# A change to a kernel

A Trainium2 kernel in Tile for eight cores. Each change is traced through the code before it is run; then its result is given, and at the end why.

## The inputs

From the reference program:

~~~python
D_MODEL = 1024
BATCH = 1
SEQ = 256
DEPTH = 2
N_MIXERS = 2
N_CONV_LAYERS = (DEPTH + N_MIXERS - 1) // N_MIXERS
N_ATTN_LAYERS = DEPTH // N_MIXERS
CONV_WIDTH = 3
N_HEADS = 16
N_KV_HEADS = 4
HEAD_DIM = D_MODEL // N_HEADS
GROUP = N_HEADS // N_KV_HEADS
WINDOW = 128
BLOCK = 128
NEG_INF = -1e30
N_BUCKETS = 32
MAX_DISTANCE = 128
PEER_HEADS = 8
N_KEYS = 128
N_EXPERTS = N_KEYS * N_KEYS
PEER_TOPK = 16
QUERY_DIM = 256
SUB_DIM = QUERY_DIM // 2
PEER_CHUNK = 128
RMS_EPS = 1e-6
kernel_name = "hybrid_conv_swa_peer_encoder"
_drawn_inputs = setup_float32
def setup_float32(seed: int = 0) -> dict:
    key = jax.random.key(0)
    ks = jax.random.split(key, 20)
    D = D_MODEL
    nrm = lambda k, shape, scale: jax.random.normal(k, shape, jnp.float32) * scale
    qkv_cols = (N_HEADS + 2 * N_KV_HEADS) * HEAD_DIM
    return {
        "x": nrm(ks[0], (BATCH, SEQ, D), 1.0),
        "conv_norm_g": 1.0 + nrm(ks[1], (N_CONV_LAYERS, D), 0.02),
        "conv_w_in": nrm(ks[2], (N_CONV_LAYERS, D, 3 * D), D ** -0.5),
        "conv_w": nrm(ks[3], (N_CONV_LAYERS, CONV_WIDTH, D), CONV_WIDTH ** -0.5),
        "conv_w_out": nrm(ks[4], (N_CONV_LAYERS, D, D), D ** -0.5),
        "attn_norm_g": 1.0 + nrm(ks[5], (N_ATTN_LAYERS, D), 0.02),
        "attn_w_qkv": nrm(ks[6], (N_ATTN_LAYERS, D, qkv_cols), D ** -0.5),
        "attn_sink": nrm(ks[7], (N_ATTN_LAYERS, N_HEADS), 0.5),
        "attn_w_o": nrm(ks[8], (N_ATTN_LAYERS, N_HEADS * HEAD_DIM, D), (N_HEADS * HEAD_DIM) ** -0.5),
        "rel_bias": nrm(ks[9], (N_BUCKETS, N_HEADS), 0.1),
        "ffn_norm_g": 1.0 + nrm(ks[10], (DEPTH, D), 0.02),
        "peer_w_q": nrm(ks[11], (DEPTH, D, PEER_HEADS * QUERY_DIM), D ** -0.5),
        "peer_subkeys": nrm(ks[12], (DEPTH, PEER_HEADS, 2, N_KEYS, SUB_DIM), SUB_DIM ** -0.5),
        "peer_u": nrm(ks[13], (DEPTH, N_EXPERTS, D), D ** -0.5),
        "peer_v": nrm(ks[14], (DEPTH, N_EXPERTS, D), D ** -0.5),
        "final_norm_g": 1.0 + nrm(ks[15], (D,), 0.02),
    }
def setup_float32(seed=0):
    import zlib
    import numpy as np
    out = dict(_drawn_inputs(seed))
    spreads = {}
    factors = {'attn_norm_g': 8.0,
     'attn_sink': 8.0,
     'rel_bias': 7.997,
     'ffn_norm_g': 8.0,
     'peer_w_q': 3.693,
     'peer_subkeys': 3.701,
     'peer_u': 4.061,
     'peer_v': 3.651,
     'final_norm_g': 2.877}
    for name, (base, spread) in spreads.items():
        noise = np.random.default_rng([zlib.crc32(name.encode()), seed]).standard_normal(out[name].shape)
        drawn = base * np.exp(spread * noise) if base else spread * noise
        out[name] = __import__('jax').numpy.asarray(drawn.astype(out[name].dtype))
    for name, factor in factors.items():
        out[name] = (out[name] * factor).astype(out[name].dtype)
    return out
def setup_inputs():
    return {k: jnp.asarray(v).astype(jnp.bfloat16) for k, v in setup_float32(0).items()}
~~~

## The kernel

This version passes the check below. Parts that the changes do not touch are left out, as marked.

~~~python
import numpy as np
import ml_dtypes
import concourse.bass as bass
from concourse import mybir
from concourse.kernels.custom_comms import mesh
F32 = mybir.dt.float32
F16 = mybir.dt.float16
BF = mybir.dt.bfloat16
U32 = mybir.dt.uint32
I32 = mybir.dt.int32
A = mybir.AluOpType
AF = mybir.ActivationFunctionType
AX = mybir.AxisListType.X
RG = [list(range(8))]
EIGHT = ("core_a", "core_b", "hbm")
EPS = 1e-6
NEG = -3.0e38
NC = 0.703952253
LAM = 4.0 / NC**6
DEPTH = 4
GROUPS_P = ((0, 4), (4, 8))
BUCKET_STARTS = [0, 1, 2, 3, 4, 5, 6, 7, 8, 12, 16, 23, 32, 46, 64, 91]
def input_shard_spec():
    return {
        "conv_w": (None, None, EIGHT),
        "rel_bias": (None, EIGHT),
        "attn_sink": (None, EIGHT),
        "peer_u": (None, EIGHT, None),
        "peer_v": (None, EIGHT, None),
    }
def bias_onehot():
    t = np.zeros((33, 512), np.float32)
    for u in range(511):
        rel = u - 255
        n = abs(rel)
        if n > 128:
            t[32, u] = -8e30
            continue
        b = max(k for k in range(16) if BUCKET_STARTS[k] <= n)
        t[b + (16 if rel > 0 else 0), u] = 8.0
    return t.astype(ml_dtypes.bfloat16)
def kernel(tc, ins, outs):
    nc = tc.nc
    V, S, P, T = nc.vector, nc.scalar, nc.gpsimd, nc.tensor
# ... lines 45 to 47 left out
    with stack:
        cp = stack.enter_context(tc.sbuf_pool(name="const", bufs=1))
        wp = stack.enter_context(tc.sbuf_pool(name="wts", bufs=1))
        ap_ = stack.enter_context(tc.sbuf_pool(name="act", bufs=1))
        sp = stack.enter_context(tc.sbuf_pool(name="small", bufs=1))
        ps = stack.enter_context(tc.psum_pool(name="psum", bufs=2))
        dp = stack.enter_context(tc.tile_pool(name="dram", bufs=1, space=bass.MemoryType.DRAM))
        pid = nc.sync.partition_id()
        sync_dep = mybir.DependencyInfo(mybir.DependencyClass.Sync, mybir.DependencyReason.DATA)
        order_dep = mybir.DependencyInfo(mybir.DependencyClass.NoSync, mybir.DependencyReason.SCHED_ONLY)
        chain = []
        def order(inst, prev):
            if prev is not None:
                tc.add_manual_dep(inst.ins, prev.ins.name, order_dep, reason="stream order")
            return inst
        def bulk(dst, src, depth=DEPTH):
            d = nc.sync.dma_start(out=dst, in_=src)
            if len(chain) >= depth:
                tc.add_manual_dep(d.ins, chain[-depth].ins.name, sync_dep, reason="bulk load pacing")
            chain.append(d)
        xnat = ap_.tile([128, 2, 1024], BF, name="xnat", tag="gsnd")
        for a in range(2):
            nc.sync.dma_start(out=xnat[:, a, :], in_=ins["x"][0, 128 * a : 128 * a + 128, :])
        grow = cp.tile([43, 128], BF, name="grow")
        gconv = cp.tile([11, 128], BF, name="gconv")
        warm = cp.tile([128, 2], F32, name="warm")
# ... lines 74 to 77 left out
        w_in = wp.tile([128, 8, 3, 128], BF, name="w_in", tag="w_a")
# ... lines 79 to 83 left out
        xown = ap_.tile([32, 1024], BF, name="xown", tag="xa")
# ... lines 85 to 88 left out
        rbx = cp.tile([33, 2], BF, name="rbx")
        V.memset(rbx[:], 1.0)
        nc.sync.dma_start(out=rbx[0:32, :], in_=ins["rel_bias"][:, :])
        ohb = sp.tile([33, 512], BF, name="ohb", tag="scs")
        nc.sync.dma_start(out=ohb[:], in_=nc.inline_tensor(bias_onehot(), name="bias_onehot")[:, :])
        snk = cp.tile([128, 2], BF, name="snk")
        nc.sync.dma_start(out=snk[:], in_=ins["attn_sink"][:, :].to_broadcast([128, 2]))
        io_i = cp.tile([128, 128], I32, name="io_i")
        P.iota(io_i[:], pattern=[[1, 128]], base=0, channel_multiplier=0)
        io_p = cp.tile([128, 1], I32, name="io_p")
        P.iota(io_p[:], pattern=[[0, 1]], base=0, channel_multiplier=1)
        io_f = cp.tile([128, 128], F32, name="io_f")
        V.tensor_copy(io_f[:], io_i[:])
        io_pf = cp.tile([128, 1], F32, name="io_pf")
        V.tensor_copy(io_pf[:], io_p[:])
        idf = cp.tile([128, 128], F32, name="idf")
        V.tensor_scalar(idf[:], io_f[:], io_pf[:, 0:1], None, A.is_equal)
        io_r = cp.tile([128, 1], F32, name="io_r")
        V.tensor_scalar(io_r[:], io_pf[:], -1.0, 127.0, A.mult, A.add)
        idr = cp.tile([128, 128], BF, name="idr")
        V.tensor_scalar(idr[:], io_f[:], io_r[:, 0:1], None, A.is_equal)
        idb = cp.tile([128, 128], BF, name="idb")
        V.tensor_copy(idb[:], idf[:])
        idh = cp.tile([128, 128], F16, name="idh")
        V.tensor_copy(idh[:], idf[:])
        ones = cp.tile([128, 128], F32, name="ones")
        V.memset(ones[:], LAM / 1024)
        epst = cp.tile([128, 32], F32, name="epst")
        V.memset(epst[:], 8 * EPS)
        iorep = cp.tile([128, 128, 8], F16, name="iorep")
        io16 = cp.tile([128, 16, 32], F16, name="io16")
        P.tensor_copy(io16[:], io_f[:, 0:16].unsqueeze(2).to_broadcast([128, 16, 32]))
        P.tensor_copy(iorep[:], io_f[:, :].unsqueeze(2).to_broadcast([128, 128, 8]))
        gall = cp.tile([128, 48], F32, name="gall")
        gps = ps.tile([128, 48], BF, name="gps", tag="mm")
        T.transpose(gps[:, 0:11], gconv[:, :], idb[0:11, 0:11])
        V.tensor_copy(gall[:, 32:43], gps[:, 0:11])
        g_conv, g_ffn, g_attn, g_fin, cw = gall[:, 32:40], (gall[:, 0:8], gall[:, 8:16]), gall[:, 16:24], gall[:, 24:32], gall[:, 40:43]
        def newton(dst, m, n, np_=128):
            ii = sp.tile([np_, n], I32, name="nw_i", tag=f"nwi{n}")
            V.tensor_scalar(ii[:].bitcast(U32), m.bitcast(U32), 1, None, A.logical_shift_right)
            y = sp.tile([np_, n], I32, name="nw_y", tag=f"nwy{n}")
            V.tensor_scalar(y[:], ii[:], -1.0, float(0x5F1FFFF9), A.mult, A.add)
            yf = y[:].bitcast(F32)
            t = sp.tile([np_, n], F32, name="nw_t", tag=f"nwt{n}")
            y1 = sp.tile([np_, n], F32, name="nw_y1", tag=f"nwy1{n}")
            V.tensor_tensor(t[:], yf, yf, A.mult)
            V.tensor_tensor(t[:], t[:], m, A.mult)
            V.scalar_tensor_tensor(y1[:], t[:], 2.38924456, yf, A.subtract, A.mult)
            V.tensor_tensor(t[:], y1[:], y1[:], A.mult)
            V.tensor_tensor(t[:], t[:], m, A.mult)
            return V.scalar_tensor_tensor(dst, t[:], 3.0 / (NC * NC), y1[:], A.subtract, A.mult)
        xh = ap_.tile([128, 2, 8, 256], F16, name="xh", tag="ah")
        for half in range(2):
            tp = ps.tile([128, 4, 256], BF, name="tp", tag="tr")
            for kk in range(4):
                k = half * 4 + kk
                for a in range(2):
                    T.transpose(tp[:, kk, a * 128 : a * 128 + 128], xnat[:, a, k * 128 : k * 128 + 128], idb[:])
            for kk in range(4):
                k = half * 4 + kk
                act_last = S.activation(xh[:, 0, k, :], tp[:, kk, :], AF.Copy, scale=g_conv[:, k : k + 1])
                dve_last = V.scalar_tensor_tensor(xh[:, 1, k, :], tp[:, kk, :], g_conv[:, k : k + 1], xh[:, 0, k, :], A.mult, A.subtract)
        ss = cp.tile([128, 2], F32, name="ss")
        junk = sp.tile([128, 2, 1024], BF, name="junk", tag="eq")
        for a in range(2):
            if a == 0:
                order(S.activation(junk[:, 0], xnat[:, a, :], AF.Square, accum_out=ss[:, a : a + 1]), act_last)
            else:
                dve_last = order(V.scalar_tensor_tensor(junk[:, 1], xnat[:, a, :], 1.0, xnat[:, a, :], A.mult, A.mult, accum_out=ss[:, a : a + 1]), dve_last)
        msA = cp.tile([128, 2], F32, name="msA")
        order(V.tensor_scalar(msA[:], ss[:], LAM / 1024, LAM * EPS, A.mult, A.add), dve_last)
        rsA = cp.tile([128, 2], F32, name="rsA")
        nw_last = newton(rsA[:], msA[:], 2)
        rb_ps = ps.tile([128, 512], F32, name="rb_ps", tag="mm")
        for a in range(2):
            rsb = sp.tile([128, 128], F32, name="rsb")
            V.tensor_copy(rsb[:], rsA[:, a : a + 1].to_broadcast([128, 128]))
            T.matmul(rb_ps[:, a * 128 : a * 128 + 128], rsb[:], idf[:], start=True, stop=True)
        phA = ap_.tile([128, 1794], F32, name="phA", tag="grcv")
        RB, cv, gb, yv, RB2, zc = (phA[:, 256 * j : 256 * j + 256] for j in range(6))
        zp = phA[:, 1536:1794]
        V.tensor_copy(RB, rb_ps[:, 0:256])
        V.memset(zp[:, 0:1], 0.0)
        V.memset(zp[:, 257:258], 0.0)
        V.tensor_tensor(RB2, RB, RB, A.mult)
        gp = {}
        pe_last = None
        for g in (1, 2, 0):
            gp[g] = ps.tile([128, 256], F32, name=f"gp{g}", tag="acc", bufs=4)
            for k in range(8):
                for hl in range(2):
                    pe_last = T.matmul(gp[g][:], w_in[:, k, g, :], xh[:, hl, k, :], start=(k == 0 and hl == 0), stop=(k == 7 and hl == 1))
            if g == 1:
                S.copy(zc, gp[1][:])
            elif g == 2:
                order(V.tensor_tensor(zc, gp[2][:], zc, A.mult), nw_last)
                V.tensor_tensor(zp[:, 1:257], zc, RB2, A.mult)
                V.tensor_scalar(cv, zp[:, 1:257], cw[:, 1:2], None, A.mult)
                V.scalar_tensor_tensor(cv, zp[:, 0:256], cw[:, 0:1], cv, A.mult, A.add)
                V.scalar_tensor_tensor(cv, zp[:, 2:258], cw[:, 2:3], cv, A.mult, A.add)
            else:
                V.tensor_tensor(gb, gp[0][:], RB, A.mult)
                V.tensor_tensor(yv, gb, cv, A.mult)
        snd = ap_.tile([128, 8, 2, 32], F16, name="sp_snd")
        yvv = yv.rearrange("p (s t) -> p s t", t=32)
        V.tensor_copy(snd[:, :, 0, :], yvv)
        dve_last = V.tensor_tensor(snd[:, :, 1, :], yvv, snd[:, :, 0, :], A.subtract)
        x0T = ap_.tile([128, 8, 32], F32, name="x0T", tag="xr", bufs=2)
        xo_ps = ps.tile([128, 8, 32], BF, name="xo_ps", tag="mm")
        for k in range(8):
            order(T.transpose(xo_ps[:, k, :], xown[:, k * 128 : k * 128 + 128], idb[0:32, 0:32]), pe_last)
        order(V.tensor_copy(x0T[:], xo_ps[:]), dve_last)
        order(T.transpose(gps[:, 16:48], grow[0:32, :], idb[0:32, 0:32]), pe_last)
        order(V.tensor_copy(gall[:, 0:32], gps[:, 16:48]), dve_last)
        snf = cp.tile([128, 2, 2], F32, name="snf")
        order(V.tensor_copy(snf[:], snk[:].unsqueeze(2).to_broadcast([128, 2, 2])), dve_last)
        nsnf = cp.tile([128, 2, 2], F32, name="nsnf")
        order(V.tensor_scalar(nsnf[:], snf[:], -1.0, None, A.mult), dve_last)
        tb_ps = ps.tile([2, 512], F32, name="tb_ps", tag="mm")
        T.matmul(tb_ps[:], rbx[:], ohb[:], start=True, stop=True)
        tb = sp.tile([2, 512], BF, name="tb", tag="eq")
        order(V.tensor_copy(tb[:], tb_ps[:]), dve_last)
        def a2a_tok(snd):
            rcv = ap_.tile([128, 8, 64], F16, name="sp_rcv")
            mesh.tile_mesh_alltoall_device(tc, rcv[:], snd[:].rearrange("p s h t -> p s (h t)"), replica_groups=RG)
            return rcv
        def proj_out(rcv, w, resid, name, prev):
            xt = ap_.tile([128, 8, 32], F32, name=name, tag="xr", bufs=2)
            for g0, g1 in GROUPS_P:
                po = ps.tile([128, 4, 64], F32, name="po", tag="mm")
# ... lines 220 to 228 left out
        class Norm:
            def __init__(self, xt, gamma, t0, w, eng=None, rows=False):
                self.rows = rows
                self.eng = eng or V
                self.xt, self.gamma, self.t0, self.w = xt, gamma, t0, w
                self.sm = ps.tile([128, 32], F32, name="sm_ps", tag="mm")
                self.xg = sp.tile([128, 8, w], F32, name="xg", tag="xg")
                self.sq = sp.tile([128, 8, w], F32, name="sq", tag="sq")
                self.red = sp.tile([128, 2, w], F32, name="red", tag="red")
                self.add_stat(epst[:, 0:w], True, False)
                self.rstd = sp.tile([128, w], F32, name="rstd", tag="rstd")
            def add_stat(self, v, start, stop):
                if self.rows:
                    return T.matmul(self.sm[0 : self.w, 0:1], v, ones[:, 0:1], start=start, stop=stop)
                return T.matmul(self.sm[:, 0 : self.w], ones[:], v, start=start, stop=stop)
            def feed(self, j, g0, g1, prev=None):
                x = self.xt[:, g0:g1, self.t0 : self.t0 + self.w]
                w = self.w
                V.tensor_tensor(self.sq[:, g0:g1], x, x, A.mult)
                V.tensor_reduce(self.red[:, j, :], self.sq[:, g0:g1].rearrange("p k t -> p t k"), AX, A.add)
                m = order(self.add_stat(self.red[:, j, :], False, j == 1), prev)
                self.eng.tensor_tensor(self.xg[:, g0:g1], x, self.gamma[:, g0:g1].unsqueeze(2).to_broadcast([128, g1 - g0, w]), A.mult)
                if j == 1 and not self.rows:
                    newton(self.rstd[:], self.sm[:, 0:w], w)
                return m
            def rb(self):
                return self.rstd[:].unsqueeze(1).to_broadcast([128, 8, self.w])
        def split_x(nm, xs, npass):
            h0, nh = nm.t0 // 16, nm.w // 16
            vw = lambda a: a.rearrange("p k (h t) -> p h k t", t=16)
            rb = nm.rstd[:].rearrange("p (h t) -> p h t", t=16).unsqueeze(2).to_broadcast([128, nh, 8, 16])
            xg = vw(nm.xg[:])
            hs = slice(h0, h0 + nh)
            V.tensor_tensor(xs[:, hs, 0], xg, rb, A.mult)
            if npass == 2:
                xn = sp.tile([128, nh, 8, 16], F32, name="xn", tag="xn")
                V.tensor_tensor(xn[:], xg, rb, A.mult)
                V.tensor_tensor(xs[:, hs, 1], xn[:], xs[:, hs, 0], A.subtract)
        def new_xs(npass):
            return ap_.tile([128, 2, npass, 8, 16], F16, name=f"xs{npass}")
        def new_xa(npass):
            return ap_.tile([128, 2, 8, npass, 8, 16], F16, name="xa", tag="xa")
        def gather_all(xs, npass):
            xr = ap_.tile([128, 8, 2, npass, 8, 16], F16, name="xa", tag="xa")
            mesh.tile_mesh_allgather_device(
                tc, xr[:].rearrange("p r a h k t -> p r (a h k t)"), xs[:].rearrange("p a h k t -> p (a h k t)"), "R p f -> S p R f", replica_groups=RG
            )
            return xr[:].rearrange("p r a h k t -> p a r h k t")
        def gather_x(xs, xa, hf):
            mesh.tile_mesh_allgather_device(
                tc, xa[:, hf].rearrange("p r h k t -> p r (h k t)"), xs[:, hf].rearrange("p h k t -> p (h k t)"), "R p f -> S p R f", replica_groups=RG
            )
        rcv = a2a_tok(snd)
        w_o = wp.tile([128, 8, 1024], BF, name="w_o0", tag="w_o")
        for k in range(8):
            bulk(w_o[:, k, :], ins["conv_w_out"][0, k * 128 : k * 128 + 128, :])
        def load_sk(l):
            skn = wp.tile([128, 2, 8, 128], BF, name="skn", tag="skT")
            flat = ins["peer_subkeys"][l].rearrange("h q (a b) d -> (h q a) (b d)", b=8)
            for a in range(2):
                bulk(skn[:, a].rearrange("p b d -> p (b d)"), flat[a * 128 : a * 128 + 128, :])
            return skn
        def load_wq(l):
            wq = wp.tile([128, 8, 2048], BF, name="wq", tag="wq")
            for k in range(8):
                for c in range(0, 2048, 1024):
                    bulk(wq[:, k, c : c + 1024], ins["peer_w_q"][l, k * 128 : k * 128 + 128, c : c + 1024])
            return wq
        def prep_sk(skn, prev=None):
            skT = skn[:].rearrange("p a b d -> p (a b) d")
            for a in range(2):
                tp = ps.tile([128, 8, 128], BF, name="tps", tag="tr")
                for b in range(8):
                    order(T.transpose(tp[:, b, :], skn[:, a, b, :], idb[:]), prev)
                S.copy(
                    skT[:, a * 8 : a * 8 + 8, :].rearrange("p m (a b) -> p m a b", b=8),
                    tp[:].rearrange("p b (m a) -> p m a b", m=8),
                )
            return skT
        def new_u():
            return [wp.tile([128, 8, 8, 128], BF, name=f"uT{j}", tag=f"uT{j}") for j in range(2)]
        def load_u(uT, l, i0, i1):
            for i in range(i0, i1):
                bulk(uT[i // 8][:, i % 8].rearrange("p k e -> p (k e)"), ins["peer_u"][l, i * 128 : i * 128 + 128, :], DEPTH if l == 0 else 2)
        def prep_u(uT, i0, i1, engines, prev=None):
            last = prev
            for i in range(i0, i1):
                blk = uT[i // 8][:, i % 8]
                tp = ps.tile([128, 8, 128], BF, name="tpu", tag="tr")
                for k in range(8):
                    m = T.transpose(tp[:, k, :], blk[:, k, :], idb[:])
                    if k == 0:
                        order(m, last)
                last = m
                if engines[i % len(engines)] == "a":
                    S.copy(blk, tp[:])
                else:
                    V.tensor_copy(blk, tp[:])
            return last
        def load_v(l):
            vt = wp.tile([128, 16, 1024], BF, name="vt", tag="vt")
            for i in range(16):
                bulk(vt[:, i, :], ins["peer_v"][l, i * 128 : i * 128 + 128, :], DEPTH if l == 0 else 2)
            return vt
        def peer(xt, xs, xa, l, wts, ublocks, early, gamma_next, done):
            skn, wq, uT, vt = wts
            npass = 2 if l == 0 else 1
            ge = ap_.tile([128, 16, 2, 128], F32 if npass == 2 else F16, name="ge", tag="ge")
            def expert_h(i2):
                prep_u(uT, max(2 * i2, ublocks), 2 * i2 + 2, "a")
                hp = ps.tile([128, 2, 256], F32, name="hp", tag="acc", bufs=4)
                for ii in range(2):
                    i = 2 * i2 + ii
                    for k in range(8):
                        for hl in range(npass):
                            mm = T.matmul(
                                hp[:, ii, :], uT[i // 8][:, i % 8, k, :], xa[:, :, :, hl, k, :],
                                start=(k == 0 and hl == 0), stop=(k == 7 and hl == npass - 1),
                            )
                return mm, S.activation(ge[:, 2 * i2 : 2 * i2 + 2].rearrange("p i h t -> p i (h t)"), hp[:], AF.Gelu)
# ... lines 349 to 352 left out
            W = 32 * npass
            qp = [ps.tile([128, 8, W], F32, name=f"qp{b}", tag="mm") for b in range(2)]
            qs = sp.tile([128, 16, npass, 32], F16, name="qs", tag=f"qs{npass}", bufs=1)
            half = lambda a: a.rearrange("p m (h t) -> p m h t", t=16)
            for b in range(2):
# ... lines 358 to 366 left out
                else:
                    qv = qp[b][:].rearrange("p m (h l t) -> p m h l t", h=2, l=2)
                    qlo = sp.tile([128, 8, 32], F32, name="qlo", tag="sq")
                    S.copy(half(qlo[:]), qv[:, :, :, 1, :])
                    qf = sp.tile([128, 8, 32], F32, name="qf", tag="xn")
# ... lines 372 to 374 left out
            sc = ps.tile([128, 2, 2, 128], F32, name="sc", tag="mm")
# ... lines 376 to 384 left out
            scs = sp.tile([128, 2, 2, 128], F32, name="scs")
# ... lines 386 to 388 left out
            sv = sp.tile([128, 2, 2, 16], F32, name="sv")
            si = sp.tile([128, 2, 2, 16], U32, name="si")
            for hh in range(2):
                for pp in range(2):
                    s_ = scs[:, hh, pp, :]
                    s2 = sp.tile([128, 128], F32, name="s2")
                    V.max(sv[:, hh, pp, 0:8], s_)
                    V.match_replace(s2[:], sv[:, hh, pp, 0:8], s_, NEG)
                    V.max(sv[:, hh, pp, 8:16], s2[:])
                    V.max_index(si[:, hh, pp, 0:8], sv[:, hh, pp, 0:8], s_)
                    V.max_index(si[:, hh, pp, 8:16], sv[:, hh, pp, 8:16], s2[:])
            sir = sp.tile([128, 2, 16, 2, 16], F16, name="sir")
            for pp in range(2):
                P.tensor_copy(sir[:, pp], si[:, :, pp, :].rearrange("p h a -> p a h").unsqueeze(3).to_broadcast([128, 16, 2, 16]))
            tv = sp.tile([128, 2, 16], F32, name="tv")
            po = sp.tile([128, 2, 16], U32, name="pos")
            for hh in range(2):
                cand = sp.tile([128, 16, 16], F32, name="cand", tag="sq")
                V.tensor_tensor(
                    cand[:], sv[:, hh, 0, :].unsqueeze(2).to_broadcast([128, 16, 16]),
                    sv[:, hh, 1, :].unsqueeze(1).to_broadcast([128, 16, 16]), A.add,
                )
                cf = cand[:].rearrange("p a b -> p (a b)")
                c2 = sp.tile([128, 256], F32, name="c2", tag="xn")
                V.max(tv[:, hh, 0:8], cf)
                V.match_replace(c2[:], tv[:, hh, 0:8], cf, NEG)
                V.max(tv[:, hh, 8:16], c2[:])
                V.max_index(po[:, hh, 0:8], tv[:, hh, 0:8], cf)
                V.max_index(po[:, hh, 8:16], tv[:, hh, 8:16], c2[:])
            sel = sp.tile([128, 3, 32], F16, name="sel")
            te = sp.tile([128, 2, 16], F32, name="te")
            V.tensor_tensor(te[:], tv[:], tv[:, :, 0:1].to_broadcast([128, 2, 16]), A.subtract)
            ee = sp.tile([128, 2, 16], F32, name="ee")
            S.activation(te[:], te[:], AF.Tanh, scale=0.5)
            V.tensor_scalar(ee[:], te[:], -1.0, 1.0, A.mult, A.add)
            V.reciprocal(ee[:], ee[:])
            V.scalar_tensor_tensor(ee[:], te[:], 1.0, ee[:], A.add, A.mult)
            pa = sp.tile([128, 2, 32], U32, name="pa")
            pv = po[:].rearrange("p a b -> p (a b)")
            V.tensor_scalar(pa[:, 0, :], pv, 4, None, A.logical_shift_right)
            V.tensor_scalar(pa[:, 1, :], pv, 15, None, A.bitwise_and)
            paf = sp.tile([128, 2, 32], F16, name="paf")
            V.tensor_copy(paf[:], pa[:])
            eq = sp.tile([128, 2, 16, 32], F16, name="eq")
            for pp in range(2):
                V.tensor_tensor(eq[:, pp], paf[:, pp, :].unsqueeze(1).to_broadcast([128, 16, 32]), io16[:], A.is_equal)
            V.tensor_tensor(eq[:], eq[:], sir[:].rearrange("p q a h k -> p q a (h k)"), A.mult)
            for w in (8, 4, 2):
                V.tensor_tensor(eq[:, :, 0:w], eq[:, :, 0:w], eq[:, :, w : 2 * w], A.add)
            V.tensor_tensor(sel[:, 0:2, :], eq[:, :, 0], eq[:, :, 1], A.add)
            zs = sp.tile([128, 2], F32, name="zs")
            V.tensor_reduce(zs[:], ee[:], AX, A.add)
            rz = sp.tile([128, 2], F32, name="rz")
            V.reciprocal(rz[:], zs[:])
            V.tensor_tensor(sel[:, 2, :].rearrange("p (h k) -> p h k", h=2), ee[:], rz[:].unsqueeze(2).to_broadcast([128, 2, 16]), A.mult)
            selh = sp.tile([128, 3, 32], F16, name="selh")
            V.transpose(selh[:].rearrange("p a b -> p (a b)"), sel[:].rearrange("p a b -> p (a b)"))
            oh = ap_.tile([128, 2, 2, 128, 8], F16, name="oh", tag="ah")
            gsnd = ap_.tile([128, 2, 128, 16], F16, name="gsnd", tag="gsnd")
            grcv = ap_.tile([128, 2, 8, 256], F16, name="grcv", tag="grcv")
            for c in range(4):
                t0, t1 = c * 8, c * 8 + 8
                bc = lambda q: selh[:, q, t0:t1].unsqueeze(1).to_broadcast([128, 128, 8])
                ohi, ohj = oh[:, c % 2, 0], oh[:, c % 2, 1]
                V.tensor_tensor(ohi, iorep[:], bc(0), A.is_equal)
                V.tensor_tensor(ohj, iorep[:], bc(1), A.is_equal)
                V.tensor_tensor(ohi, ohi, bc(2), A.mult)
                for c2_ in range(2):
                    gps_ = ps.tile([128, 4, 128], F32, name="gps_", tag="mm")
                    for tt in range(4):
                        t = 4 * c2_ + tt
                        T.matmul(gps_[:, tt, :], ohj[:, :, t], ohi[:, :, t], start=True, stop=True)
                    tb0 = (t0 + 4 * c2_) % 16
                    S.copy(gsnd[:, c // 2, :, tb0 : tb0 + 4], gps_[:].rearrange("p t i -> p i t"))
                if c % 2 == 1:
                    hf = c // 2
# ... lines 465 to 471 left out
            ah = ap_.tile([128, 2, 16, 128], F16, name="ah", tag="ah")
            odt = F32 if npass == 2 else F16
            osn = ap_.tile([128, 2, 2, 512], odt, name="osn", tag="ge")
            orc = ap_.tile([128, 2, 2, 9, 64], odt, name="orc", tag="gsnd")
# ... lines 476 to 478 left out
            xo = ap_.tile([128, 8, 32], F32, name=f"xpeer{l}", tag="xr", bufs=2)
# ... lines 480 to 486 left out
            for hf in range(2):
                nm = Norm(xo, gamma_next, 16 * hf, 16, rows=(l == 1))
                for j, (g0, g1) in enumerate(GROUPS_P):
                    vp = ps.tile([128, 4, 128], F32, name="vp", tag="acc", bufs=4)
                    for db in range(g0, g1):
                        for i in range(16):
                            last = mm = T.matmul(vp[:, db - g0, :], vt[:, i, db * 128 : db * 128 + 128], ah[:, hf, i, :], start=(i == 0), stop=(i == 15))
                            if hf == 1 and db == 4 and i == 0:
                                order(mm, sm0)
                    piece = osn[:, hf, j].rearrange("p (s k t) -> p s k t", s=8, t=16)
                    rpiece = orc[:, hf, j, 0:8]
                    src = vp[:].rearrange("p k (s t) -> p s k t", t=16)
                    if hf == 1 and j == 1 and l == 0:
                        S.copy(piece[:, :, 0:2], src[:, :, 0:2])
                        V.tensor_copy(piece[:, :, 2:4], src[:, :, 2:4])
                    else:
                        S.copy(piece, src)
                    mesh.tile_mesh_alltoall_device(tc, rpiece, piece.rearrange("p s k t -> p s (k t)"), replica_groups=RG)
                    if hf == 1 and j == 0:
                        done(0, nm0, None)
                    if hf == 1 and j == 1:
                        last = done(-1, nm0, last)
                    tsl = slice(16 * hf, 16 * hf + 16)
                    V.tensor_reduce(xo[:, g0:g1, tsl], orc[:, hf, j].rearrange("p r (k t) -> p k t r", t=16), AX, A.add)
                    m = nm.feed(j, g0, g1, last if hf == 1 and j == 1 else None)
                nm0, sm0 = nm, m
            return xo, done(1, nm, m)
        uT = new_u()
        load_u(uT, 0, 0, 16)
        wq = load_wq(0)
        skn = load_sk(0)
        pe_last = prep_u(uT, 0, 5, "a", pe_last)
        vt = load_v(0)
        tbd = dp.tile([2, 512], BF, name="tbd")
        nc.sync.dma_start(out=tbd[:, :], in_=tb[:])
        bt = cp.tile([128, 2, 2, 256], BF, name="bt")
        for q in range(2):
            base = tbd[:, :]
            src = bass.AP(base.tensor, base.offset + 128 - 128 * q, [[1, 128], [512, 2], [1, 256]])
            nc.sync.dma_start(out=bt[:, :, q, :], in_=src)
        x1, pe_last = proj_out(rcv, w_o, x0T, "x1", pe_last)
        xs = new_xs(2)
        nm = Norm(x1, g_ffn[0], 0, 32, P)
        nm.feed(0, 0, 4)
        pe_last = nm.feed(1, 4, 8)
        split_x(nm, xs, 2)
        xa = gather_all(xs, 2)
        prep_u(uT, 5, 10, "a", pe_last)
        xs_a = new_xs(2)
        xa_a = [None]
        def after0(hf, nm, last):
            if hf < 0:
                gather_x(xs_a, xa_a[0], 0)
                return prep_u(uT1, 0, 4, "a", last)
            if hf == 0:
                xa_a[0] = new_xa(2)
            split_x(nm, xs_a, 2)
            if hf == 1:
                gather_x(xs_a, xa_a[0], 1)
            return last
        w_a = wp.tile([128, 8, 320], BF, name="w_a", tag="w_a")
# ... lines 548 to 556 left out
        w_o1 = wp.tile([128, 8, 1024], BF, name="w_o1", tag="w_o")
        for k in range(8):
            bulk(w_o1[:, k, :], ins["attn_w_o"][0, k * 128 : k * 128 + 128, :])
        skn1 = load_sk(1)
        wq1 = load_wq(1)
        uT1 = new_u()
        load_u(uT1, 1, 0, 16)
        x2, pe_last = peer(x1, xs, xa, 0, (skn, wq, uT, vt), 10, 4, g_attn, after0)
        vt1 = load_v(1)
        xa = xa_a[0]
        qk_ps = ps.tile([128, 2, 256], F32, name="qk_ps", tag="mm")
        vT_ps = ps.tile([64, 256], F32, name="vT_ps", tag="mm")
        qT = ap_.tile([128, 256], F32, name="qT")
        kT = ap_.tile([128, 256], F32, name="kT")
        vT = ap_.tile([64, 256], F16, name="vT")
        nat = lambda a, hf: a.rearrange("p (r h t) -> p h r t", h=2, t=16)[:, hf]
        rt = lambda a: a.rearrange("p (r t) -> p r t", t=16)
        def project(hf, dst, c0, c1, prev=None):
            for k in range(8):
                for hl in range(2):
                    m = T.matmul(dst, w_a[:, k, c0:c1], xa[:, hf, :, hl, k, :], start=(k == 0 and hl == 0), stop=(k == 7 and hl == 1))
                    if k == 0 and hl == 0:
                        order(m, prev)
            return m
        cs = [slice(128 * hf, 128 * hf + 128) for hf in range(2)]
        pe_last = project(0, qk_ps[:, 0, cs[0]], 0, 128, pe_last)
        S.copy(nat(qT[:], 0), rt(qk_ps[:, 0, cs[0]]))
        pe_last = project(0, qk_ps[:, 1, cs[0]], 128, 256, pe_last)
        V.tensor_copy(nat(kT[:], 0), rt(qk_ps[:, 1, cs[0]]))
        pe_last = project(0, vT_ps[:, cs[0]], 256, 320, pe_last)
        V.tensor_copy(nat(vT[:], 0), rt(vT_ps[:, cs[0]]))
        pe_last = prep_u(uT1, 4, 5, "a", pe_last)
        pe_last = project(1, qk_ps[:, 1, cs[1]], 128, 256, pe_last)
        V.tensor_copy(nat(kT[:], 1), rt(qk_ps[:, 1, cs[1]]))
        pe_last = project(1, qk_ps[:, 0, cs[1]], 0, 128, pe_last)
        S.copy(nat(qT[:], 1), rt(qk_ps[:, 0, cs[1]]))
        mx = ap_.tile([128, 2, 2], F32, name="mx")
        nmx = ap_.tile([128, 2, 2], F32, name="nmx")
        rsum = ap_.tile([128, 2, 2], F32, name="rsum")
        pe = ap_.tile([128, 2, 2, 256], F16, name="pe", tag="grcv")
        lg = [ps.tile([128, 2, 256], F32, name=f"lg{h}", tag="acc", bufs=4) for h in range(2)]
        for h in range(2):
            for q in range(2):
                T.matmul(lg[h][:, q, :], qT[64 * h : 64 * h + 64, 128 * q : 128 * q + 128], kT[64 * h : 64 * h + 64, :], start=True, stop=False)
                pe_last = T.matmul(lg[h][:, q, :], idr[:], bt[:, h, q, :], start=False, stop=True)
            V.tensor_reduce(mx[:, h, :], lg[h][:], AX, A.max)
# ... lines 603 to 607 left out
        v_ps = ps.tile([128, 2, 64], F16, name="v_ps", tag="tr")
        for a in range(2):
            T.transpose(v_ps[:, a, :], vT[:, a * 128 : a * 128 + 128], idh[0:64, 0:64])
        vv = ap_.tile([128, 2, 64], F16, name="vv")
        V.tensor_copy(vv[:], v_ps[:])
        es = ap_.tile([128, 2, 2], F32, name="es")
# ... lines 614 to 617 left out
        o_ps = ps.tile([128, 2, 2, 64], F32, name="o_ps", tag="mm")
        for h in range(2):
            pT_ps = ps.tile([128, 2, 256], F16, name="pT_ps", tag="tr")
# ... lines 621 to 623 left out
            pT = sp.tile([128, 2, 256], F16, name="pT", tag=("xg", "sq")[h])
# ... lines 625 to 631 left out
        on = sp.tile([128, 2, 2, 64], F32, name="on", tag="xn")
        os_ = sp.tile([128, 2, 2, 128], F16, name="os_", tag="eq")
# ... lines 634 to 637 left out
        oT_ps = ps.tile([128, 2, 256], F16, name="oT_ps", tag="tr")
        for hl in range(2):
            for q in range(2):
                pe_last = T.transpose(oT_ps[:, hl, 128 * q : 128 * q + 128], os_[:, hl, q, :], idh[:])
        snd = ap_.tile([128, 8, 2, 32], F16, name="sp_snd")
# ... lines 643 to 645 left out
        pe_last = prep_u(uT1, 5, 8, "av", pe_last)
        x3, pe_last = proj_out(rcv, w_o1, x2, "x3", pe_last)
        xs1 = new_xs(1)
        nm = Norm(x3, g_ffn[1], 0, 32, P)
        nm.feed(0, 0, 4)
        pe_last = nm.feed(1, 4, 8)
        split_x(nm, xs1, 1)
        xa1 = gather_all(xs1, 1)
        prep_u(uT1, 8, 10, "a", pe_last)
        yo_t = []
        def after1(hf, nm, last):
            if hf < 0:
                return last
            rs = sp.tile([16, 1], F32, name="rs")
            newton(rs[:], nm.sm[0:16, 0:1], 1, 16)
            if hf == 0:
                yo_t.append(ap_.tile([16, 2, 1024], BF, name="yo", tag="grcv"))
            yo = yo_t[0][:, hf]
            for j in range(2):
                yo_ps = ps.tile([16, 512], F32, name="yo_ps", tag="tr")
                for k in range(4):
                    T.transpose(yo_ps[:, k * 128 : k * 128 + 128], nm.xg[:, 4 * j + k], idf[:])
                dst = yo[:, 512 * j : 512 * j + 512]
                if j == 0:
                    S.activation(dst, yo_ps[:], AF.Copy, scale=rs[:, 0:1])
                else:
                    V.tensor_scalar(dst, yo_ps[:], rs[:, 0:1], None, A.mult)
            if hf == 1:
                ya = wp.tile([16, 8, 1024], BF, name="ya0", tag="uT0")
                yc = wp.tile([16, 8, 1024], BF, name="ya1", tag="uT1")
                with tc.collective(replica_groups=RG, shared_outs=[ya[:], yc[:]], sems=1) as cc:
                    (recv,) = cc.sems
                    n = cc.remote_dma_broadcast_einops(ya[:], yo_t[0][:, 0], remote_sem=recv, repeat="R p f -> S p R f")
                    n += cc.remote_dma_broadcast_einops(yc[:], yo_t[0][:, 1], remote_sem=recv, repeat="R p f -> S p R f")
                    cc.wait_inc(recv, n, acquire=[ya[:], yc[:]])
                for h, y in ((0, ya), (1, yc)):
                    nc.sync.dma_start(out=out[0, :, :].rearrange("(r h t) d -> h t r d", h=2, t=16)[h], in_=y[:])
            return last
        peer(x3, xs1, xa1, 1, (skT1, wq1, uT1, vt1), 10, 0, g_fin, after1)
~~~

## The check

Each version is built for the chip and then run in the instruction-level simulator with its race detector on. The run must end, and the outputs must be finite and agree with the reference within bounds. A version can fail by a data race, a semaphore race, a deadlock, NaN or inf, wrong values, a read of memory that it has not written, or a refusal by the build. The simulator fills memory that was never written with NaN and refuses most reads of bytes that still belong to an earlier tile. Tile gives a tile its slot at its first write; tiles of one tag take their slots in the order in which the code first writes them, while other ready work may be reordered; a deadlock over slots is found when the kernel is built. The race detector takes semaphore waits and drains, with what follows from them, as order. Queue order serves between TensorE's matmuls and transposes, except in the row-tile case below; on another engine it does not order a compute instruction's write after an earlier compute instruction's read, whatever the distance. It also counts as data races, when nothing orders them, two engines on one PSUM bank and 32-partition quadrant, reads included; two matmuls from different row tiles of one tiling mode into one bank and quadrant; and two Pool instructions in which different Q7 cores both read or both write the same 16 partitions, the cores being counted from each operand's start partition. A wait on an engine's compute instruction covers its earlier compute instructions. Most reads of SBUF or PSUM bytes last written under another tensor's name are refused, padding included.

## Change 1, to the kernel above

~~~diff
--- before.py
+++ after.py
@@ -111,6 +111,11 @@
         V.tensor_copy(idb[:], idf[:])
         idh = cp.tile([128, 128], F16, name="idh")
         V.tensor_copy(idh[:], idf[:])
+        wz = sp.tile([128, 256], BF, name="wz", tag="sq")
+        V.memset(wz[:], 0.0)
+        wz_ps = ps.tile([128, 256], F32, name="wz_ps", tag="acc", bufs=4)
+        for _ in range(14):
+            T.matmul(wz_ps[:], wz[:, 0:128], wz[:], start=True, stop=True)
         ones = cp.tile([128, 128], F32, name="ones")
         V.memset(ones[:], LAM / 1024)
         epst = cp.tile([128, 32], F32, name="epst")
@@ -119,6 +124,8 @@
         io16 = cp.tile([128, 16, 32], F16, name="io16")
         P.tensor_copy(io16[:], io_f[:, 0:16].unsqueeze(2).to_broadcast([128, 16, 32]))
         P.tensor_copy(iorep[:], io_f[:, :].unsqueeze(2).to_broadcast([128, 128, 8]))
+        cand = cp.tile([128, 2, 136], F32, name="cand")
+        P.memset(cand[:], NEG)
         gall = cp.tile([128, 48], F32, name="gall")
         gps = ps.tile([128, 48], BF, name="gps", tag="mm")
         T.transpose(gps[:, 0:11], gconv[:, :], idb[0:11, 0:11])
@@ -139,6 +146,20 @@
             V.tensor_tensor(t[:], t[:], m, A.mult)
             return V.scalar_tensor_tensor(dst, t[:], 3.0 / (NC * NC), y1[:], A.subtract, A.mult)
         xh = ap_.tile([128, 2, 8, 256], F16, name="xh", tag="ah")
+        ss = cp.tile([128, 2], F32, name="ss")
+        junk = sp.tile([128, 2, 1024], BF, name="junk", tag="eq")
+        for a in range(2):
+            act_last = S.activation(junk[:, a], xnat[:, a, :], AF.Square, accum_out=ss[:, a : a + 1])
+        msA = cp.tile([128, 2], F32, name="msA")
+        V.tensor_scalar(msA[:], ss[:], LAM / 1024, LAM * EPS, A.mult, A.add)
+        rsA = cp.tile([128, 2], F32, name="rsA")
+        newton(rsA[:], msA[:], 2)
+        rb_ps = ps.tile([128, 256], F32, name="rb_ps", tag="mm")
+        phA = ap_.tile([128, 1794], F32, name="phA", tag="grcv")
+        RB, cv, gb, yv, RB2, zc = (phA[:, 256 * j : 256 * j + 256] for j in range(6))
+        zp = phA[:, 1536:1794]
+        gp = {g: ps.tile([128, 256], F32, name=f"gp{g}", tag="acc", bufs=4) for g in (1, 2, 0)}
+        pe_last = None
         for half in range(2):
             tp = ps.tile([128, 4, 256], BF, name="tp", tag="tr")
             for kk in range(4):
@@ -147,49 +168,28 @@
                     T.transpose(tp[:, kk, a * 128 : a * 128 + 128], xnat[:, a, k * 128 : k * 128 + 128], idb[:])
             for kk in range(4):
                 k = half * 4 + kk
-                act_last = S.activation(xh[:, 0, k, :], tp[:, kk, :], AF.Copy, scale=g_conv[:, k : k + 1])
-                dve_last = V.scalar_tensor_tensor(xh[:, 1, k, :], tp[:, kk, :], g_conv[:, k : k + 1], xh[:, 0, k, :], A.mult, A.subtract)
-        ss = cp.tile([128, 2], F32, name="ss")
-        junk = sp.tile([128, 2, 1024], BF, name="junk", tag="eq")
-        for a in range(2):
-            if a == 0:
-                order(S.activation(junk[:, 0], xnat[:, a, :], AF.Square, accum_out=ss[:, a : a + 1]), act_last)
-            else:
-                dve_last = order(V.scalar_tensor_tensor(junk[:, 1], xnat[:, a, :], 1.0, xnat[:, a, :], A.mult, A.mult, accum_out=ss[:, a : a + 1]), dve_last)
-        msA = cp.tile([128, 2], F32, name="msA")
-        order(V.tensor_scalar(msA[:], ss[:], LAM / 1024, LAM * EPS, A.mult, A.add), dve_last)
-        rsA = cp.tile([128, 2], F32, name="rsA")
-        nw_last = newton(rsA[:], msA[:], 2)
-        rb_ps = ps.tile([128, 512], F32, name="rb_ps", tag="mm")
-        for a in range(2):
-            rsb = sp.tile([128, 128], F32, name="rsb")
-            V.tensor_copy(rsb[:], rsA[:, a : a + 1].to_broadcast([128, 128]))
-            T.matmul(rb_ps[:, a * 128 : a * 128 + 128], rsb[:], idf[:], start=True, stop=True)
-        phA = ap_.tile([128, 1794], F32, name="phA", tag="grcv")
-        RB, cv, gb, yv, RB2, zc = (phA[:, 256 * j : 256 * j + 256] for j in range(6))
-        zp = phA[:, 1536:1794]
-        V.tensor_copy(RB, rb_ps[:, 0:256])
-        V.memset(zp[:, 0:1], 0.0)
-        V.memset(zp[:, 257:258], 0.0)
-        V.tensor_tensor(RB2, RB, RB, A.mult)
-        gp = {}
-        pe_last = None
-        for g in (1, 2, 0):
-            gp[g] = ps.tile([128, 256], F32, name=f"gp{g}", tag="acc", bufs=4)
-            for k in range(8):
+                order(S.activation(xh[:, 0, k, :], tp[:, kk, :], AF.Copy, scale=g_conv[:, k : k + 1]), act_last)
+                V.scalar_tensor_tensor(xh[:, 1, k, :], tp[:, kk, :], g_conv[:, k : k + 1], xh[:, 0, k, :], A.mult, A.subtract)
+        for k in range(8):
+            if k == 4:
+                for a in range(2):
+                    m = T.matmul(rb_ps[:, a * 128 : a * 128 + 128], rsA[:, a : a + 1].to_broadcast([128, 128]), idf[:], start=True, stop=True)
+                    pe_last = order(m, pe_last)
+                V.tensor_copy(RB, rb_ps[:])
+                V.tensor_tensor(RB2, RB, RB, A.mult)
+                V.memset(zp[:, 0:1], 0.0)
+                V.memset(zp[:, 257:258], 0.0)
+            for g in (1, 2, 0):
                 for hl in range(2):
-                    pe_last = T.matmul(gp[g][:], w_in[:, k, g, :], xh[:, hl, k, :], start=(k == 0 and hl == 0), stop=(k == 7 and hl == 1))
-            if g == 1:
-                S.copy(zc, gp[1][:])
-            elif g == 2:
-                order(V.tensor_tensor(zc, gp[2][:], zc, A.mult), nw_last)
-                V.tensor_tensor(zp[:, 1:257], zc, RB2, A.mult)
-                V.tensor_scalar(cv, zp[:, 1:257], cw[:, 1:2], None, A.mult)
-                V.scalar_tensor_tensor(cv, zp[:, 0:256], cw[:, 0:1], cv, A.mult, A.add)
-                V.scalar_tensor_tensor(cv, zp[:, 2:258], cw[:, 2:3], cv, A.mult, A.add)
-            else:
-                V.tensor_tensor(gb, gp[0][:], RB, A.mult)
-                V.tensor_tensor(yv, gb, cv, A.mult)
+                    m = T.matmul(gp[g][:], w_in[:, k, g, :], xh[:, hl, k, :], start=(k == 0 and hl == 0), stop=(k == 7 and hl == 1))
+                    pe_last = order(m, pe_last)
+        V.tensor_tensor(zc, gp[1][:], RB2, A.mult)
+        V.tensor_tensor(zp[:, 1:257], gp[2][:], zc, A.mult)
+        V.tensor_scalar(cv, zp[:, 1:257], cw[:, 1:2], None, A.mult)
+        V.tensor_tensor(gb, gp[0][:], RB, A.mult)
+        V.scalar_tensor_tensor(cv, zp[:, 0:256], cw[:, 0:1], cv, A.mult, A.add)
+        V.scalar_tensor_tensor(cv, zp[:, 2:258], cw[:, 2:3], cv, A.mult, A.add)
+        V.tensor_tensor(yv, gb, cv, A.mult)
         snd = ap_.tile([128, 8, 2, 32], F16, name="sp_snd")
         yvv = yv.rearrange("p (s t) -> p s t", t=32)
         V.tensor_copy(snd[:, :, 0, :], yvv)
@@ -325,10 +325,12 @@
                 else:
                     V.tensor_copy(blk, tp[:])
             return last
-        def load_v(l):
+        def load_v(l, after=None):
             vt = wp.tile([128, 16, 1024], BF, name="vt", tag="vt")
             for i in range(16):
-                bulk(vt[:, i, :], ins["peer_v"][l, i * 128 : i * 128 + 128, :], DEPTH if l == 0 else 2)
+                bulk(vt[:, i, :], ins["peer_v"][l, i * 128 : i * 128 + 128, :])
+                if i == 0 and after is not None:
+                    tc.add_manual_dep(chain[-1].ins, after.ins.name, sync_dep, reason="bulk load pacing")
             return vt
         def peer(xt, xs, xa, l, wts, ublocks, early, gamma_next, done):
             skn, wq, uT, vt = wts
@@ -402,14 +404,15 @@
                 P.tensor_copy(sir[:, pp], si[:, :, pp, :].rearrange("p h a -> p a h").unsqueeze(3).to_broadcast([128, 16, 2, 16]))
             tv = sp.tile([128, 2, 16], F32, name="tv")
             po = sp.tile([128, 2, 16], U32, name="pos")
+            ra = lambda a0, a1, b0, b1: sv[:, :, 0, a0:a1].unsqueeze(3).to_broadcast([128, 2, a1 - a0, b1 - b0])
+            rb_ = lambda a0, a1, b0, b1: sv[:, :, 1, b0:b1].unsqueeze(2).to_broadcast([128, 2, a1 - a0, b1 - b0])
+            c8 = cand[:].rearrange("p h (a b) -> p h a b", b=8)
+            V.tensor_tensor(c8[:, :, 0:8, :], ra(0, 8, 0, 8), rb_(0, 8, 0, 8), A.add)
+            V.tensor_tensor(c8[:, :, 8:16, 0:1], ra(8, 16, 0, 1), rb_(8, 16, 0, 1), A.add)
+            V.tensor_tensor(c8[:, :, 16:17, :], ra(0, 1, 8, 16), rb_(0, 1, 8, 16), A.add)
             for hh in range(2):
-                cand = sp.tile([128, 16, 16], F32, name="cand", tag="sq")
-                V.tensor_tensor(
-                    cand[:], sv[:, hh, 0, :].unsqueeze(2).to_broadcast([128, 16, 16]),
-                    sv[:, hh, 1, :].unsqueeze(1).to_broadcast([128, 16, 16]), A.add,
-                )
-                cf = cand[:].rearrange("p a b -> p (a b)")
-                c2 = sp.tile([128, 256], F32, name="c2", tag="xn")
+                cf = cand[:, hh]
+                c2 = sp.tile([128, 136], F32, name="c2", tag="xn")
                 V.max(tv[:, hh, 0:8], cf)
                 V.match_replace(c2[:], tv[:, hh, 0:8], cf, NEG)
                 V.max(tv[:, hh, 8:16], c2[:])
@@ -425,13 +428,16 @@
             V.scalar_tensor_tensor(ee[:], te[:], 1.0, ee[:], A.add, A.mult)
             pa = sp.tile([128, 2, 32], U32, name="pa")
             pv = po[:].rearrange("p a b -> p (a b)")
-            V.tensor_scalar(pa[:, 0, :], pv, 4, None, A.logical_shift_right)
-            V.tensor_scalar(pa[:, 1, :], pv, 15, None, A.bitwise_and)
+            V.tensor_scalar(pa[:, 0, :], pv, 3, 15, A.logical_shift_right, A.bitwise_and)
+            V.tensor_scalar(pa[:, 1, :], pv, 4, 8, A.logical_shift_right, A.bitwise_and)
+            V.scalar_tensor_tensor(pa[:, 1, :], pv, 7, pa[:, 1, :], A.bitwise_and, A.bitwise_or)
             paf = sp.tile([128, 2, 32], F16, name="paf")
             V.tensor_copy(paf[:], pa[:])
             eq = sp.tile([128, 2, 16, 32], F16, name="eq")
-            for pp in range(2):
-                V.tensor_tensor(eq[:, pp], paf[:, pp, :].unsqueeze(1).to_broadcast([128, 16, 32]), io16[:], A.is_equal)
+            V.tensor_tensor(
+                eq[:], paf[:].unsqueeze(2).to_broadcast([128, 2, 16, 32]),
+                io16[:].unsqueeze(1).to_broadcast([128, 2, 16, 32]), A.is_equal,
+            )
             V.tensor_tensor(eq[:], eq[:], sir[:].rearrange("p q a h k -> p q a (h k)"), A.mult)
             for w in (8, 4, 2):
                 V.tensor_tensor(eq[:, :, 0:w], eq[:, :, 0:w], eq[:, :, w : 2 * w], A.add)
@@ -451,7 +457,7 @@
                 bc = lambda q: selh[:, q, t0:t1].unsqueeze(1).to_broadcast([128, 128, 8])
                 ohi, ohj = oh[:, c % 2, 0], oh[:, c % 2, 1]
                 V.tensor_tensor(ohi, iorep[:], bc(0), A.is_equal)
-                V.tensor_tensor(ohj, iorep[:], bc(1), A.is_equal)
+                (P if c % 2 else V).tensor_tensor(ohj, iorep[:], bc(1), A.is_equal)
                 V.tensor_tensor(ohi, ohi, bc(2), A.mult)
                 for c2_ in range(2):
                     gps_ = ps.tile([128, 4, 128], F32, name="gps_", tag="mm")
@@ -496,9 +502,9 @@
                     piece = osn[:, hf, j].rearrange("p (s k t) -> p s k t", s=8, t=16)
                     rpiece = orc[:, hf, j, 0:8]
                     src = vp[:].rearrange("p k (s t) -> p s k t", t=16)
-                    if hf == 1 and j == 1 and l == 0:
-                        S.copy(piece[:, :, 0:2], src[:, :, 0:2])
-                        V.tensor_copy(piece[:, :, 2:4], src[:, :, 2:4])
+                    if hf == 1 and j == 1:
+                        S.copy(piece[:, 0:4], src[:, 0:4])
+                        V.tensor_copy(piece[:, 4:8], src[:, 4:8])
                     else:
                         S.copy(piece, src)
                     mesh.tile_mesh_alltoall_device(tc, rpiece, piece.rearrange("p s k t -> p s (k t)"), replica_groups=RG)
@@ -512,10 +518,11 @@
                 nm0, sm0 = nm, m
             return xo, done(1, nm, m)
         uT = new_u()
-        load_u(uT, 0, 0, 16)
+        load_u(uT, 0, 0, 6)
         wq = load_wq(0)
         skn = load_sk(0)
-        pe_last = prep_u(uT, 0, 5, "a", pe_last)
+        load_u(uT, 0, 6, 16)
+        pe_last = prep_u(uT, 0, 4, "a", pe_last)
         vt = load_v(0)
         tbd = dp.tile([2, 512], BF, name="tbd")
         nc.sync.dma_start(out=tbd[:, :], in_=tb[:])
@@ -531,7 +538,7 @@
         pe_last = nm.feed(1, 4, 8)
         split_x(nm, xs, 2)
         xa = gather_all(xs, 2)
-        prep_u(uT, 5, 10, "a", pe_last)
+        prep_u(uT, 4, 6, "a", pe_last)
         xs_a = new_xs(2)
         xa_a = [None]
         def after0(hf, nm, last):
@@ -561,8 +568,7 @@
         wq1 = load_wq(1)
         uT1 = new_u()
         load_u(uT1, 1, 0, 16)
-        x2, pe_last = peer(x1, xs, xa, 0, (skn, wq, uT, vt), 10, 4, g_attn, after0)
-        vt1 = load_v(1)
+        x2, pe_last = peer(x1, xs, xa, 0, (skn, wq, uT, vt), 6, 3, g_attn, after0)
         xa = xa_a[0]
         qk_ps = ps.tile([128, 2, 256], F32, name="qk_ps", tag="mm")
         vT_ps = ps.tile([64, 256], F32, name="vT_ps", tag="mm")
@@ -587,7 +593,8 @@
         V.tensor_copy(nat(vT[:], 0), rt(vT_ps[:, cs[0]]))
         pe_last = prep_u(uT1, 4, 5, "a", pe_last)
         pe_last = project(1, qk_ps[:, 1, cs[1]], 128, 256, pe_last)
-        V.tensor_copy(nat(kT[:], 1), rt(qk_ps[:, 1, cs[1]]))
+        kt_last = V.tensor_copy(nat(kT[:], 1), rt(qk_ps[:, 1, cs[1]]))
+        vt1 = load_v(1, kt_last)
         pe_last = project(1, qk_ps[:, 0, cs[1]], 0, 128, pe_last)
         S.copy(nat(qT[:], 1), rt(qk_ps[:, 0, cs[1]]))
         mx = ap_.tile([128, 2, 2], F32, name="mx")
@@ -654,8 +661,10 @@
         prep_u(uT1, 8, 10, "a", pe_last)
         yo_t = []
         def after1(hf, nm, last):
+            if hf == 0:
+                return last
             if hf < 0:
-                return last
+                hf = 0
             rs = sp.tile([16, 1], F32, name="rs")
             newton(rs[:], nm.sm[0:16, 0:1], 1, 16)
             if hf == 0:
@@ -664,7 +673,7 @@
             for j in range(2):
                 yo_ps = ps.tile([16, 512], F32, name="yo_ps", tag="tr")
                 for k in range(4):
-                    T.transpose(yo_ps[:, k * 128 : k * 128 + 128], nm.xg[:, 4 * j + k], idf[:])
+                    last = order(T.transpose(yo_ps[:, k * 128 : k * 128 + 128], nm.xg[:, 4 * j + k], idf[:]), last)
                 dst = yo[:, 512 * j : 512 * j + 512]
                 if j == 0:
                     S.activation(dst, yo_ps[:], AF.Copy, scale=rs[:, 0:1])
~~~

### Trace

1. The hunks in the diff's order.
 - `wz` (sp, tag "sq") and `wz_ps` (PSUM, tag "acc") feed 14 matmuls.
 - A constant `cand` [128,2,136] F32 is filled with NEG by Pool.
 - Phase A: the second Square pass moves to ScalarE too, `rsA` feeds a matmul directly, and `rsb` goes. The three `gp` groups interleave over k, and `zc` takes RB2 first.
 - `load_v` gains `after`, and layer 1 uses depth 4.
 - Candidates shrink to 17 rows of 8, with a new index decode and one merged `eq` compare.
 - `ohj` moves to Pool for odd c.
 - The last `piece` splits over s in both layers.
 - Bulk loads are reordered, `ublocks` goes 10 to 6 and `early` 4 to 3, and `vt1` loads after `kt_last`.
 - `after1` does half 0 at hf = -1, and its transposes are chained.

2. Warm-up. `V.memset(wz[:], 0.0)` writes all 256 columns before the matmuls read them. "acc" has 4 slots: `wz_ps`, `gp1`, `gp2`, `gp0`. `wz_ps` has only TensorE accessors and is never read. "sq" gets 512 B where Norm's `sq` needs 8·32·4 = 1024 B, so the slot does not grow. Nothing here is shared with a later reader.

3. Phase A, TensorE side. For k = 0 the order is g = 1, 2, 0, with `start` at hl = 0 in each. Could one start clear another group's bits? The Trainium skill (PSUM) says a clear covers one 2 KiB bank; the three tiles hold separate banks, so each group keeps its sums. At k = 4 two fp32 matmuls go to `rb_ps`, tag "mm", in a fourth bank. They write columns 0–127 and 128–255; the second start clears the first's bits but not its data, and neither half accumulates afterwards. At k = 7, hl = 1, stop closes each group.
 The stationary operand is `rsA[:, a:a+1].to_broadcast([128,128])`, fp32 with free step 0 and dim 0 stepping one row. The sum over p of rsA[p]·idf[p,n] equals rsA[n], which is what `rsb` gave. The operand is in SBUF, and dim 0 still supplies the partitions.

4. Phase A, vector side. `act_last` is set in the Square loop before its first use. `dve_last` is next set at `dve_last = V.tensor_tensor(snd[:, :, 1, :], ...)`, before its first remaining printed use. Is all of `phA` written before it is read? RB and RB2 come at k = 4, as do `zp` columns 0 and 257. `zc` = gp1·RB2 and `zp` 1..256 = gp2·zc follow; then come `cv`, `gb` and `yv`. Each vector op has at most one PSUM input. The product gp1·gp2·RB² is the earlier value regrouped. "mm" holds `gps` and `rb_ps`; copying to RB frees the latter for `xo_ps`, so no slot cycle arises.

5. `cand` and its view. Pool fills all 272 elements, and the tile is constant, so its name and bytes persist. Inside `peer`, `cand` is no longer assigned, so the outer name resolves. `c8` is [128,2,17,8]. First write: rows 0–7, b 0–7. Second: rows 8–15, b 0. Third: row 16, a 0 with b 8–15. Do the sixteen largest sums always fall there? With both lists sorted, (a,b) has at least (a+1)(b+1)-1 sums no smaller, so (a+1)(b+1) ≤ 16 suffices; a ≥ 8 forces b = 0, and b ≥ 8 forces a = 0. There are 80 live entries, so NEG filler is not chosen, and `match_replace` writes `c2`, not `cand`. The second layer rewrites the same 80 positions.
 Shapes: `ra(8,16,0,1)` is [128,2,8,1], as is `rb_`; `ra(0,1,8,16)` is [128,2,1,8], as is `rb_`. Each has three free dims, as in `split_x`.

6. Decode. p = 0: a 0, b 0. p = 63: a = 7, b = 7. p = 64: a = 8, b = 0. p = 120: a = 15, b = (7&8)|0 = 0. p = 128: 16&15 = 0 for a, b = (8&8)|0 = 8. p = 135: a 0, b 15. Are the immediates bits? The Trainium skill (DVE scalar operands) makes an immediate a raw 32-bit pattern in bit-vector mode. `tensor_scalar` already passes integers 4 and 15 with these operators. `scalar_tensor_tensor` with 7 on U32 operands is a new form; how its scalar is encoded is not printed, which leaves a small doubt. The merged compare broadcasts `paf` over 16 and `io16` over pp, the same elements as the two old calls.

7. Pool `ohj`. At c = 1 Pool writes `oh[:,1,1]`; V writes `oh[:,1,0]`. At c = 3 the Pool write follows the c = 1 matmul reads through Tile's tracking of `oh`. All operands are F16 in SBUF and start at partition 0, so each core stays on its own 16 partitions.

8. Split of `piece`. ScalarE reads s 0–3 and VectorE s 4–7 of one `vp` bank. Would this collide? Both accesses belong to one tile, and Tile serializes two engines on one bank within a tensor. The halves together cover all 8 of s before the all-to-all reads `piece`.

9. Loads. Prepared blocks are 0–3, then 4–5, six in all. `expert_h(0..2)` covers blocks 0–5, and `max(2*i2, 6)` gives empty ranges. i2 = 3 prepares 6–7, and i2 = 7 prepares 14–15. Each block is transposed once. Where `early` is consumed is left out. `vt1` block 0 waits for `kt_last`, which needs layer 0 output and `w_a`, both earlier; the other blocks reach back four in the chain. No bulk load that `kt_last` needs sits behind `vt1`.

10. `after1` and "xg", one slot. Previously half 0's transposes came before half 1's `feed(0)`. Now `done(0)` returns, half 1's `feed(0)` first writes the new `xg`, and only then does `done(-1)` trace the transposes of `nm0.xg`. Does the slot close a cycle? The new `xg` write needs those transposes. They need `idf`, a "tr" slot, and `last`, the final `vp` matmul of hf 1, j 1. That matmul needs `ah`, `vt`, an "acc" slot and the order after `sm0` from half 0; none needs the new `xg`. The "acc" copies go to `osn`, also independent. So the transposes can be scheduled ahead of the blocked vector write, and the cycle is absent. `load_u(uT1, ...)` likewise writes ahead of `uT`'s reads in the code.

11. The rest of that path. `nm0.sm` now lives until `done(-1)`; with half 1's `sm` that is two "mm" slots, and `yo_ps` uses "tr". `hf = 0` appends `yo` before half 1 indexes it. Half 1's second statistic is ordered after the half 0 transposes, which need nothing from it.

12. Space: `cand` adds 1088 B and `rsb` frees 512 B, so growth is small. No fault has been found. The riskiest access is the early write of half 1's `xg`, closed by the transposes depending on nothing that needs the new `xg`; next is the integer scalar 7. The forecast is a pass.

Verdict before the run: it passes the check (chance of passing: 77 in 100).

### Result

The version was refused by the build.

~~~text
AssertionError: tensor_tensor on nc.gpsimd: is_equal with in0 dt.float16, in1 dt.float16 and out dt.float16 has no Pool-engine datapath: with a floating-point out the Pool engine runs only pow, or add, subtract and mult on floating-point inputs (neuron-cc: NCC_IBIR766 "the Pool engine only supports pow/add/subtract/mult for float TensorTensor", or NCC_IXCG966 / NCC_IXCG083 when in0 is a 32- or 64-bit integer); use nc.vector.tensor_tensor
~~~

## Trying a fix

The message refuses a Pool `tensor_tensor` whose operator is `is_equal` and whose in0, in1 and out are float16. Change 1's `(P if c % 2 else V).tensor_tensor(ohj, iorep[:], bc(1), A.is_equal)` builds that at c = 1: `iorep`, `selh` and `oh` are all F16. Step 7 checked slots, memory and partitions of this line, not the operator. In a `tensor_tensor` with a floating-point output Pool runs only pow, add, subtract and mult, as the message puts it, so this compare needs VectorE. A repair should still hand Pool a share of the odd chunks. The neighbouring `V.tensor_tensor(ohi, ohi, bc(2), A.mult)` has the same shapes and an allowed operator, so it takes that share. Printed elsewhere, Pool runs `iota`, `memset`, `tensor_copy` and Norm's F32 mult, and no other compare, so nothing else printed has this slip.

~~~diff
--- before.py
+++ after.py
@@ -458,6 +458,6 @@
                 ohi, ohj = oh[:, c % 2, 0], oh[:, c % 2, 1]
                 V.tensor_tensor(ohi, iorep[:], bc(0), A.is_equal)
-                (P if c % 2 else V).tensor_tensor(ohj, iorep[:], bc(1), A.is_equal)
-                V.tensor_tensor(ohi, ohi, bc(2), A.mult)
+                V.tensor_tensor(ohj, iorep[:], bc(1), A.is_equal)
+                (P if c % 2 else V).tensor_tensor(ohi, ohi, bc(2), A.mult)
                 for c2_ in range(2):
                     gps_ = ps.tile([128, 4, 128], F32, name="gps_", tag="mm")
~~~

Both compares now run on VectorE, and Pool gets a float16 mult, which the message allows. Its input and output are the same elements of `ohi`, starting at partition 0, so each core keeps its own partitions; Tile orders it after the compare and before the matmuls. No tile or byte is added. The refusal came early in the build of `peer`'s one-hots, so a later fault may be hidden: half 1's `xg` slot, SBUF space or the values. The line with the integer scalar 7 stands before the refused one and has already been traced without a refusal. Chance of passing: 77 in 100.

The patched version passed the check.

The run confirms that the message is gone and that the float16 `mult` on Pool builds and gives passing values; the patched version was not run on a chip. The patch cures the fault. It gives up Pool's compare of `ohj` beside VectorE's compare of `ohi`: Pool's share for odd `c` is now the multiply, which must wait for that `ohi` compare. The other hunks passed only together. No other printed line needs mending.

## Why change 1 failed

The deciding rule comes from the build's message: an elementwise operation between two tensors exists on Pool, for a floating-point output, only for a short list of arithmetic operators, and a compare is outside it. The engine, the operator and the dtypes decide together, whatever the addresses or the order. Before the change `V.tensor_tensor(ohj, iorep[:], bc(1), A.is_equal)` kept this compare on VectorE for every `c`, which protected it.

On a chip. The build refuses this version, so no program exists and nothing reaches a chip.

The trace in hindsight. Step 7 went wrong by what it left out, not by its sentence, which is true: "All operands are F16 in SBUF and start at partition 0, so each core stays on its own 16 partitions." It tested memory, partitions and ordering, and took for granted that Pool has the operator. The changed line showed `P` and `A.is_equal` together, and the declarations gave F16. The printed kernel gave no precedent: its Pool calls are `iota`, `tensor_copy` and, through `Norm(x1, g_ffn[0], 0, 32, P)` and its twin for `x3`, a float `A.mult`, while every printed `is_equal` was on `V`. That gap was reason to doubt the line, though the exact list came only with the message.

Step 6 left a doubt over the integer scalar 7 in `scalar_tensor_tensor`; the patched version keeps that line and passes. Step 10's argument for the `xg` slot leads to no deadlock at the build either. Step 12's "No fault has been found" followed from the gap in step 7, and its two named risks were not the fault.

To carry over. When a `tensor_tensor` moves from VectorE to Pool, check the operator together with the input and output dtypes against what Pool accepts: a float16 `mult` builds, a float16 `is_equal` does not.
